# A change to a kernel

A Trainium2 kernel in raw Bass. Each change is traced through the code before it is run; then its result is given, and at the end why.

## The inputs

From the reference program:

~~~python
D_MODEL = 1024
BATCH = 1
SEQ = 1024
DEPTH = 1
GLA_HEADS = 4
GLA_KEY_DIM = D_MODEL // 2
GLA_VALUE_DIM = D_MODEL
GLA_HEAD_K = GLA_KEY_DIM // GLA_HEADS
GLA_HEAD_V = GLA_VALUE_DIM // GLA_HEADS
GATE_RANK = 16
GATE_NORMALIZER = 16.0
CHUNK = 64
POOL_GROUPS = 4
POOL_WIDTH = D_MODEL // 2
POOL_GROUP_W = POOL_WIDTH // POOL_GROUPS
POOL_OUT_GROUP_W = D_MODEL // POOL_GROUPS
POOL_WINDOWS = (2, 4, 8, 16)
N_BRANCHES = 2
D_FF = -(-8 * D_MODEL // (3 * 256)) * 256
IN_WIDTH = 2 * GLA_KEY_DIM + 2 * GLA_VALUE_DIM + 2 * GATE_RANK + POOL_WIDTH + N_BRANCHES * D_MODEL
EPS = 1e-6
ML_HEADS = 4
ML_QK = 64
ML_V = 128
ML_CONV = 4
ML_CHUNK = 64
MLA_HEADS = 8
MLA_NOPE = 64
MLA_ROPE = 32
MLA_V = 64
MLA_Q_RANK = 256
MLA_KV_RANK = 128
ROPE_THETA = 10000.0
Q_BLOCK = 128
D_FF_2 = 4 * D_MODEL
ML_WIDTH = ML_HEADS * ML_V
MLA_WIDTH = MLA_HEADS * MLA_V
MIX_WIDTH = ML_WIDTH + MLA_WIDTH
QK_COLS = 2 * ML_HEADS * ML_QK
GATE_COLS = 2 * ML_HEADS
_drawn_inputs = setup_inputs
def setup_inputs(seed=0):
    out = dict(first_inputs(seed))
    for name, value in second_inputs(seed + 1).items():
        if name != "x":
            out[name + "_2"] = value
    return out
def setup_inputs(seed=0):
    import zlib
    import numpy as np
    out = dict(_drawn_inputs(seed))
    spreads = {}
    factors = {'b_decay_fwd': 3.6,
     'b_decay_bwd': 3.493,
     'conv_b_2': 23.009,
     'q_norm_2': 6.955,
     'kv_norm_2': 4.3,
     'ml_head_norm_2': 8.0}
    for name, (base, spread) in spreads.items():
        noise = np.random.default_rng([zlib.crc32(name.encode()), seed]).standard_normal(out[name].shape)
        drawn = base * np.exp(spread * noise) if base else spread * noise
        out[name] = jnp.asarray(drawn.astype(out[name].dtype))
    for name, factor in factors.items():
        out[name] = (out[name] * factor).astype(out[name].dtype)
    return out
~~~

## The kernel

This version passes the check below. Parts that the changes do not touch are left out, as marked.

~~~python
import itertools
from contextlib import ExitStack
import concourse.bass as bass
from concourse import mybir
ALU = mybir.AluOpType
ACT = mybir.ActivationFunctionType
AX = mybir.AxisListType
F32 = mybir.dt.float32
F32R = mybir.dt.float32r
I32 = mybir.dt.int32
BF16 = mybir.dt.bfloat16
P = 128
D = 1024
T = 1024
KT = D // P
HALF = 512
# ... lines 17 to 21 left out
BIG = 3.0e38
# ... lines 23 to 47 left out
for _i, (_name, _n) in enumerate(NORMS):
# ... lines 49 to 78 left out
AT = {pr: m for m, pr in enumerate(SEQ)}
OUTS_OF_PAIR = ("u2", "u3", "22", "11", "21", "12")
POSTS = [(0, "u2"), (1, "u2")] + [(p, what) for p in range(2) for what in OUTS_OF_PAIR[1:]]
POSTS += [(p, what) for p in range(2, N_PAIR) for what in OUTS_OF_PAIR]
POST_AT = {pw: n for n, pw in enumerate(POSTS)}
# ... lines 84 to 92 left out
    for first, versions, at, free in ((0, (1, 2, 3), [order.index(r) for r in range(7)], 7),
                                      (P2, (4, 5, 6, 7), [5, 1, 2, 0, 4, 3, 6], 7)):
# ... lines 95 to 109 left out
def posted(p, what):
    return POST_AT[p, what] + 1
# ... lines 112 to 132 left out
SEMS = ("p_norm pt_out w_hi w_split unit_done sq_done sq_added norm_sum norm_mean rstd_ready hi_ready lo_ready "
        "consts_ready vec_loaded vec_t xt_tr cols_ready xt_ev x_spilled gla_loaded "
        "qk_loaded v_loaded r_loaded wup_zero z_ready vt_ready sc_ready kdt_ready kv_ready "
        "o_ready o_sum o_stored z_log vtok_ready e_ready sc_fwd kdtok_ready osq_ready r_silu o_rstd o_hi "
        "rmask_ready z_min la_ready b_step dec_ready qk_weighted sc_tile state_step o_norm o_gate "
        "o_lo wpool_loaded u_loaded yb_ready gates_sig merged_hi pool_consts pool_step "
        "pooled_ready merged_lo yb_scaled merged_ready g_again h_times y_made fin_done "
        "mla_loaded latent_hi rope_sin kr_copied vh_tok p_ready mixa_hi ang_step "
        "latent_lo cs_moved lat_loaded side_sq lat_sum lat_mean lat_rstd lat_normed q_copied q_a q_rope rs_inv mixa_lo s_stat "
        "vh_t s_ready pt_ready pv_ready gates_loaded conv_loaded mv_loaded om_loaded "
        "f_log mq_stored  qk_back w_summed num_copied den_ready hsq_sum conv_silu mv_tok om_sig st_exp h_sq h_rstd mixm_hi ml_consts w_ready "
        "m_step g_step conv_step st_w h_step mixm_lo am_t mv_t st_ready ho_ready "
        "y_scaled x_added out_t out_ev x3_turned x3_out").split()
PAIRED = ("x_loaded o_back gab_loaded  r_stored stored unit_out w_landed x_back x1_spilled").split()
LATER = {"sw_sum": ("z_log", 24), "sw_hi": ("e_ready", 32), "sw_lo": ("state_step", 56),
         "s_product": ("kv_ready", 16), "s_first": ("kdtok_ready", 8), "s_post": ("qk_weighted", 32),
         "s_pre": ("b_step", 24), "b_hi": ("vtok_ready", 8), "b_lo": ("la_ready", 8), "t_made": ("dec_ready", 8),
# ... lines 150 to 156 stand in the diff
OPERANDS = (("r_loaded", 64), ("v_loaded", 64), ("qk_loaded", 128), ("o_stored", 96), ("u_loaded", 64),
            ("gla_loaded", 48), ("wpool_loaded", 16))
ROWS_LATER = (("conv_loaded", 16), ("mla_loaded", 32))
ODD_HEADS = (("merged_hi", 8), ("merged_lo", 8))
X1_BACK = (("sc_fwd", 4), ("sc_tile", 4), ("vt_ready", 8), ("o_ready", 8))
# ... lines 162 to 165 left out
def two_block_kernel(nc, A, out):
    ctx = ExitStack()
    def dram(name, shape):
        return nc.dram_tensor(name, shape, F32, kind="Internal").ap()
# ... lines 170 to 192 left out
    with ctx:
        def sb(name, shape, dt=F32, c=ctx):
            return c.enter_context(nc.sbuf_tensor(name, shape, dt))
        S = {n: ctx.enter_context(nc.semaphore(n)) for n in SEMS}
# ... lines 197 to 202 left out
        def count(name, *v):
            if name in ("op_landed", "x1_back"):
                return S[name][v[0]], (OPERANDS if name == "op_landed" else X1_BACK)[v[0]][1] + v[1]
            if len(v) == 2:
                return S[name][v[0]], LATER_PAIRED[name][1][v[0]] + v[1]
            return S[name], LATER[name][1] + v[0]
# ... lines 209 to 215 left out
        PS = [ctx.enter_context(nc.psum_tensor(f"ps{i}", [P, T], F32)) for i in range(4)]
# ... lines 217 to 223 left out
        ident = sb("ident", [P, P])
        ones = sb("ones", [P, P])
        maskb = sb("maskb", [P, P])
        negm = sb("negm", [P, P])
        cols = sb("cols", [P, NVEC])
        small = sb("small", [P, 64])
# ... lines 230 to 264 left out
        with ExitStack() as s:
            kT = sb("kT", [P, 8, T], F32, s)
            Vt = sb("Vt", [P, C, 8, 64], F32, s)
            x4 = sb("x4", [P, 4, T], F32, s)
# ... lines 269 to 280 left out
        def at(name, shape, kb, dt=F32):
            return nc.alloc_sbuf_tensor_at(name, shape, dt, offset=LEFT + int(kb * KB))
        LEFT = 16512
        R0 = 75.5
        ophi = [at(f"op_hi{r}", [P, 4, HALF], R0 + 16 * r, F32R) for r in range(8)]
        oplo = [at(f"op_lo{r}", [P, 4, HALF], R0 + 16 * r + 8, F32R) for r in range(8)]
        fresh = [at(f"op_raw{r}", [P, 4, HALF], R0 + 16 * r + 8) for r in range(8)]
        ophi3 = [at(f"op3_hi{r}", [P, 3, HALF], R0 + 16 * r, F32R) for r in range(8)]
        oplo3 = [at(f"op3_lo{r}", [P, 3, HALF], R0 + 16 * r + 6, F32R) for r in range(8)]
        fresh3 = [at(f"op3_raw{r}", [P, 3, HALF], R0 + 16 * r + 6) for r in range(8)]
        first_block = at("first_block", [P, 4, HALF], R0 + 112)
        s4_first, p6_first = at("sw_sum4", [P, 4 * P], R0 + 98), at("s_p6", [P, HALF], R0 + 112)
# ... lines 293 to 296 left out
        sums_at = {0: (68, R0 + 122, R0 + 120), 1: (R0 + 112, R0 + 114, R0 + 116),
                   P2: (R0 + 120, R0 + 122, R0 + 124), None: (64, 66, 68)}
        wsums_ = {q: [at(f"sw_sum{q}_{i}", [P, 4 * P], kb) for i, kb in enumerate(kbs)] for q, kbs in sums_at.items()}
        first_, u2a, u2b, u3_ = [at(f"s_{n}", [P, HALF], kb) for n, kb in
                                 (("p0", R0 + 128), ("u2", R0 + 130), ("u2_of_1", R0 + 118), ("u3", 70))]
# ... lines 302 to 304 left out
        sqa, sqb_, ssqA, ssqB = [at(n, [P, T], R0 + kb) for n, kb in
                                 (("sq_a", 32), ("sq_b", 36), ("sq_sum_a", 40), ("sq_sum_b", 28))]
        raw_in2, whi_in2, wlo_in2 = (at("w_raw_in2", [P, KT * P], R0 + 12), at("w_hi_in2", [P, KT * P], R0 + 60, F32R),
                                     at("w_lo_in2", [P, KT * P], R0 + 44, F32R))
        g1hi, g1lo = at("g1hi", [P, KT, T], R0 + 64, F32R), at("g1lo", [P, KT, T], R0 + 96, F32R)
        negg = emcol[:, 0:KT]
        sqe, ssqe = at("sq_end", [P, 2, T], R0), at("sq_sum_end", [P, T], R0 + 8)
# ... lines 312 to 317 stand in the diff
        O_ORDER = (0, 1, 2, 3, 4, 6, 7, 5)
        gq, gk, gv, gr = acc[:, 0, :], acc[:, 1, :], acc[:, 2:4, :], acc[:, 4:6, :]
        rmask, bm = acc[:, 6, :], acc[:, 7, :]
        lrT = ssq[0:32, :]
        block = ctx.enter_context(nc.Block())
# ... lines 323 to 338 left out
        def split_head(pool, h, i):
# ... lines 340 to 348 left out
            pool.tensor_tensor(hi, r, ones[:, 0:1].to_broadcast([P, nk * P]), ALU.mult).then_inc(S["w_hi"], 1)
# ... lines 350 to 354 left out
        def split_unit(pool, u, nk=KT, pieces=1):
# ... lines 356 to 360 left out
            for s in cuts:
                ins = pool.tensor_tensor(whi[:, u.par, s], raw[:, u.par, s], ones[:, 0:1].to_broadcast([P, n]), ALU.mult)
# ... lines 363 to 375 left out
        def mm_unit(pe, u, xhi, xlo, nk=KT, wait_k=None, pair=None, to=None, ks=None, w=None, begin=True, end=True,
# ... lines 377 to 385 left out
            for k in ks:
# ... lines 387 to 389 left out
                for n, (w, x) in enumerate(((w_h, xhi), (w_h, xlo), (w_l, xhi))):
# ... lines 391 to 414 left out
        def sum_tokens(pe, pair, tiles):
            for c in range(C):
                for k, src in enumerate(tiles):
                    mm = pe.matmul(PS[pair][:, c * P:(c + 1) * P], src[:, c * P:(c + 1) * P], ones[:, :],
                                   start=(k == 0), stop=(k == len(tiles) - 1))
            return mm
        def spread_tokens(pe, pair, diagonal):
            for b in range(2):
                mm = pe.matmul(PS[pair][:, b * HALF:(b + 1) * HALF], ones[:, :],
                               diagonal[:, b * HALF:(b + 1) * HALF], start=True, stop=True)
            return mm
        def diagonal(dve, out, i):
            return dve.tensor_tensor(by_tile(out), ident[:, :].rearrange("p (o t) -> p o t", o=1)
# ... lines 428 to 434 left out
        def norm_mean(dve, name, nk, ps=2):
# ... lines 436 to 440 left out
            dve.reciprocal(tok(0), tok(0)).then_inc(S["norm_mean"], 1)
# ... lines 442 to 448 left out
        def scale_hi(act, k, src, g, hi):
            act.activation(hi[:, k, :], src, ACT.Copy, scale=g).then_inc(S["hi_ready"], 1)
# ... lines 451 to 475 left out
        def store_dve(dve, u, first, before, pair=None):
# ... lines 477 to 493 left out
        def start_pool(pool):
            pool.memset(ident[:, :], 0.0).then_inc(S["consts_ready"], 1)
            pool.memset(ones[:, :], 1.0).then_inc(S["consts_ready"], 1)
            pool.memset(maskb[:, :], 1.0).then_inc(S["consts_ready"], 1)
            pool.memset(negm[:, :], 0.0).then_inc(S["consts_ready"], 1)
            pool.wait_ge(S["consts_ready"], 4)
            pool.affine_select(out=ident[:, :], in_=ident[:, :], compare_op=ALU.not_equal, fill=1.0, base=0,
                               pattern=[[-1, P]], channel_multiplier=1).then_inc(S["consts_ready"], 1)
            pool.affine_select(out=maskb[:, :], in_=maskb[:, :], compare_op=ALU.is_gt, fill=0.0, base=0,
                               pattern=[[-1, P]], channel_multiplier=1).then_inc(S["consts_ready"], 1)
            pool.affine_select(out=negm[:, :], in_=negm[:, :], compare_op=ALU.is_ge, fill=-BIG, base=0,
                               pattern=[[-1, P]], channel_multiplier=1).then_inc(S["consts_ready"], 1)
# ... lines 506 to 518 left out
        def start_pe(pe):
            pe.wait_ge(S["consts_ready"], N_CONST)
            for h in range(2):
                if h == 1:
                    pe.wait_ge(S["vec_loaded"], 16 * len(VEC_ROWS))
                    pe.transpose(PS[2][:, 0:NVEC], vrow[0:NVEC, :], ident[0:NVEC, 0:NVEC]).then_inc(S["vec_t"], 1)
                pe.wait_ge(S["x_loaded"][h], 16)
                for k in range(KT):
# ... lines 527 to 530 left out
                    for c in range(4):
                        tr = pe.transpose(bank[:, c * P:(c + 1) * P],
                                          xin[:, 4 * h + c, k * P:(k + 1) * P], ident[:, :])
                    tr.then_inc(S["xt_tr"], 1)
# ... lines 535 to 647 left out
        def gla_pe(pe):
# ... lines 649 to 659 left out
            def turn_v(h):
# ... lines 661 to 663 left out
                for half in range(2):
# ... lines 665 to 669 left out
                    for c in range(4):
                        for e in range(2):
                            tr = pe.transpose(PS[2 + half][:, c * 256 + e * P:c * 256 + (e + 1) * P],
                                              gv[:, e, (4 * half + c) * P:(4 * half + c + 1) * P], ident[:, :])
                    tr.then_inc(S["vt_ready"], 1)
# ... lines 675 to 686 left out
            def turn_k(h, d):
# ... lines 688 to 692 left out
                for c in range(C):
                    tr = pe.transpose(PS[2][:, c * P:(c + 1) * P], kd[:, c * P:(c + 1) * P], ident[:, :])
                tr.then_inc(S["kdt_ready"], 1)
            def keys_values(h, d):
                pe.wait_ge(S["kdtok_ready"], 2 * h + d + 1)
                for i, c in enumerate(order(d)[:C - 1]):
# ... lines 699 to 703 left out
            def output(h):
# ... lines 705 to 707 left out
                for e in range(2):
                    for c in range(C):
# ... lines 710 to 715 left out
                        for i, (w, x) in enumerate(terms):
                            mm = pe.matmul(o, w, x, start=(i == 0), stop=(i == len(terms) - 1))
                    mm.then_inc(S["o_ready"], 1)
            def square_sum(h):
# ... lines 720 to 723 left out
                sum_tokens(pe, 3, [mn]).then_inc(S["o_sum"], 1)
            def spread_norm(h):
                pe.wait_ge(S["o_norm"], 4 * h + 4)
                spread_tokens(pe, 3, mn).then_inc(S["o_sum"], 1)
# ... lines 728 to 768 left out
        def gla_act(act):
# ... lines 770 to 774 left out
            def gate_log(h, d):
                n = 2 * h + d
                bias = col("b_decay_bwd" if d else "b_decay_fwd", h)
# ... lines 778 to 780 left out
                act.activation(lt[:, :], PS[3 - 2 * d][:, :], ACT.Abs, bias=bias).then_inc(S["z_log"], 1)
                act.wait_ge(S["z_log"], 3 * n + 1)
                act.activation(lt[:, :], lt[:, :], ACT.Exp, scale=-1.0).then_inc(S["z_log"], 1)
                act.wait_ge(S["z_log"], 3 * n + 2)
                act.activation(lt[:, :], lt[:, :], ACT.Ln, bias=1.0).then_inc(S["z_log"], 1)
            for h in range(GH):
                for d in range(2):
# ... lines 788 to 790 left out
                    for i, (ready, src, scale) in enumerate(
# ... lines 792 to 798 left out
                        act.activation(Ering[m % 2], src[:, :], ACT.Exp, scale=scale).then_inc(S["e_ready"], 1)
# ... lines 800 to 833 left out
                act.wait_ge(S["o_sum"], 2 * h + 2)
                act.activation(mn[:, :], PS[3][:, :], ACT.Sqrt).then_inc(S["o_rstd"], 1)
        def gla_dve(dve):
# ... lines 837 to 868 left out
            for h in range(GH):
                for d in range(2):
# ... lines 871 to 883 left out
                    dve.tensor_copy(small[:, 40:40 + C].rearrange("p (c o) -> p c o", o=1),
# ... lines 885 to 920 left out
                    for i in range(C - 1):
# ... lines 922 to 928 left out
                        else:
                            dve.wait_ge(S["state_step"], (C - 1) * n + i)
                            ins = dve.scalar_tensor_tensor(
                                out=St[:, d, od[i + 1], :], in0=St[:, d, od[i], :],
                                scalar=small[:, 40 + od[i]:41 + od[i]], in1=kv, op0=ALU.mult, op1=ALU.add)
# ... lines 934 to 942 left out
                dve.wait_ge(S["o_sum"], 2 * h + 1)
# ... lines 944 to 946 left out
                dve.reciprocal(tok(0), tok(0)).then_inc(S["o_norm"], 1)
# ... lines 948 to 995 left out
        def merge_pe(pe):
# ... lines 997 to 1004 left out
            def yb(j):
# ... lines 1006 to 1011 left out
                if j >= 2:
                    pe.wait_ge(S["yb_scaled"], j - 1)
# ... lines 1014 to 1039 left out
        def merge_dve(dve):
# ... lines 1041 to 1047 left out
            def pool(g):
# ... lines 1049 to 1066 left out
                for n, (t, count) in enumerate(edges):
# ... lines 1068 to 1076 left out
            for j in range(KT):
# ... lines 1078 to 1088 left out
                dve.scalar_tensor_tensor(out=b, in0=yb_bank(j)[:, :], scalar=col("pool_scale", j), in1=b,
                                         op0=ALU.mult, op1=ALU.mult).then_inc(S["yb_scaled"], 1)
                dve.wait_ge(S["unit_out"][u.par], u.nth())
                dve.wait_ge(S["yb_scaled"], j + 1)
# ... lines 1093 to 1116 left out
        def wo_pe(pe):
            for j in range(KT):
                u = Step(U_WO + j)
                if j < 2:
                    pe.wait_ge(S["yb_scaled"], KT - 1 + j)
# ... lines 1122 to 1127 left out
        def made(what, k):
            return MADE.index((what, k)) + 1
# ... lines 1130 to 1135 left out
        def wo_act(act):
            for k in range(KT):
# ... lines 1138 to 1142 left out
                act.activation(hi_of(0, 0 if k < 4 else 4)[:, k % 4, :], acc[:, k, H1], ACT.Copy, scale=gain1(k))\
# ... lines 1144 to 1150 left out
                if k < 4:
                    act.wait_ge(*count("t_made", made("d", k)))
                    act.activation(hi_of(0, 3)[:, k, :], acc[:, k, H1], ACT.Copy, scale=negg[:, k:k + 1])\
# ... lines 1154 to 1159 left out
        def y_act(act, k):
# ... lines 1161 to 1165 left out
            act.activation(y_of(k), acc[:, 4 + k, H2], ACT.Copy, scale=gain1(4 + k)).then_inc(S["y_made"], 1)
# ... lines 1167 to 1230 left out
        def t34_lo(dve, i, k):
            r, what = ((2, "T3"), (5, "T4"))[i]
            dve.wait_ge(*count("t_hi", 8 + 4 * i + k + 1))
            dve.wait_ge(*count("t_made", made(what, k)))
            dve.tensor_tensor(lo_of(0, r)[:, k, :], fresh_of(0, r)[:, k, :], hi_of(0, r)[:, k, :].bitcast(F32),
                              ALU.subtract).then_inc(S["t_lo"], 1)
        def t34_hi(act, i, k):
            r, what = ((2, "T3"), (5, "T4"))[i]
            act.wait_ge(*count("t_made", made(what, k)))
# ... lines 1240 to 1244 left out
        def f1_sp(sp):
            for p in range(P2):
# ... lines 1247 to 1261 left out
                if p == P1O + 1:
                    sp.wait_ge(*count("hid_stored", 0, 32 * ((N_HID1 + 1) // 2)))
                    for n, k in enumerate((1, 3)):
# ... lines 1265 to 1288 left out
        def f1_pe(pe):
# ... lines 1290 to 1295 left out
            for c in range(C):
                mm = pe.matmul(SUMS1[:, c, :], ssq[:, c * P:(c + 1) * P], ones[:, 0:P // 2], start=True, stop=True)
# ... lines 1298 to 1301 left out
            for b in range(2):
                mm = pe.matmul(SPREAD1[b], ones[:, :], ssq[:, b * HALF:(b + 1) * HALF], start=True, stop=True)
# ... lines 1304 to 1361 left out
        def gate_post(dve, p, what):
            i = p // 2
            n, t = {"22": (6, H2), "11": (0, H1), "21": (4, H1), "12": (3, H2)}[what]
            if what == "11":
# ... lines 1366 to 1368 left out
            post_sum(dve, p, what, hidden(i, n))
            dve.wait_ge(*count("s_post", posted(p, what)))
# ... lines 1371 to 1375 left out
        def up_post(dve, p, what):
            i = p // 2
            n, x, at = {"22": (6, 1, 1), "11": (0, None, 2), "21": (4, 2, 3), "12": (3, 5, 4)}[what]
            if what == "11":
# ... lines 1380 to 1383 left out
            post_sum(dve, p, what, hidden(i, x))
            dve.wait_ge(*count("s_post", posted(p, what)))
# ... lines 1386 to 1393 left out
        def mean1_dve(dve):
# ... lines 1395 to 1398 left out
            dve.reciprocal(tok(0), tok(0)).then_inc(S["norm_mean"], 1)
            dve.wait_ge(S["norm_mean"], 3 * n - 1)
            diagonal(dve, ssq[:, :], 0).then_inc(S["norm_mean"], 1)
        def f1_dve(dve):
# ... lines 1403 to 1426 left out
            for what in OUTS_OF_PAIR[2:]:
                gate_post(dve, 0, what)
            post_u3(dve, 1)
            for which, what in enumerate(OUTS_OF_PAIR[2:]):
                gate_again(dve, 0, which)
                up_post(dve, 1, what)
# ... lines 1433 to 1441 left out
        def f1_in_dve(dve, p):
# ... lines 1443 to 1460 left out
            for n, what in enumerate(OUTS_OF_PAIR[2:]):
                if gate:
                    gate_post(dve, p, what)
                else:
                    up_post(dve, p, what)
# ... lines 1466 to 1472 left out
        def fin_squares(act, n):
# ... lines 1474 to 1478 left out
            act.activation(sqb_[:, :], acc[:, k, :], ACT.Square, scale=col("norm_final", k))\
               .then_inc(S["side_sq"], 1)
        def fin_hi(act, n):
# ... lines 1482 to 1484 left out
            act.activation(g1hi[:, k, :], acc[:, k, :], ACT.Copy, scale=gg[:, k:k + 1]).then_inc(S["hi_ready"], 1)
# ... lines 1486 to 1514 left out
        def in2_weights_pool(pool, i):
            u = Step(U_IN2 + i)
            if i == 0:
                pool.wait_ge(S["w_landed"][u.par], u.landed())
                pool.tensor_tensor(whi_in2[:, :], raw_in2[:, :], ones[:, 0:1].to_broadcast([P, KT * P]), ALU.mult)\
# ... lines 1520 to 1538 left out
        def fin_means(dve):
# ... lines 1540 to 1546 left out
            dve.reciprocal(tok(1), tok(1)).then_inc(S["fin_done"], 1)
# ... lines 1548 to 1563 left out
        def in2_sp(sp):
            for j, t in enumerate(IN2_ORDER):
# ... lines 1566 to 1592 left out
            return ALL_IN[(U_IN2 + j) % 2] + 16 * (j // 2 + 1)
        def in2_pool(pool):
            for j in range(N_IN2):
                if j >= 2:
                    split_unit(pool, Step(U_IN2 + j))
# ... lines 1598 to 1603 stand in the diff
                if j == 0:
                    mm_unit(pe, Step(U_IN2), g1hi, g1lo, ks=FIN, w=(whi_in2, wlo_in2), wait_k=lambda k:
                            pe.wait_ge(S["lo_ready"], OPERAND["mix2"] + FIN.index(k) + 1))
                else:
                    mm_unit(pe, Step(U_IN2 + j), g1hi, g1lo,
# ... lines 1609 to 1611 left out
                if j == 8:
                    pe.wait_ge(S["g_step"], 3 * C - 1)
                    pe.wait_ge(S["rstd_ready"], NORM_AT["mix2"] + 1)
                    for w, row in enumerate((arow, mrow)):
                        for i in range(C):
                            tr = pe.transpose(PS[2][:, 32 * w + 4 * i:32 * w + 4 * i + 4],
                                              row[:, i * P:(i + 1) * P], ident[0:4, 0:4])
                    tr.then_inc(S["am_t"], 1)
# ... lines 1620 to 1627 left out
        def in2_act(act):
            for j in range(N_IN2):
# ... lines 1630 to 1635 left out
                if j == 8:
                    act.wait_ge(S["am_t"], 1)
                    act.activation(acol, PS[2][:, 0:32], ACT.Copy)
                    act.activation(emcol[:, :], PS[2][:, 32:64], ACT.Exp, scale=-1.0)
# ... lines 1640 to 1649 left out
                if j == 12:
                    for k in range(3):
                        act.wait_ge(S["lat_normed"], k + 1)
                        gain = col("q_norm_2", k) if k < 2 else col("kv_norm_2", 0)
                        act.activation(m2hi[:, k, :], lat[:, k, :], ACT.Copy, scale=gain)\
# ... lines 1655 to 1696 left out
        acol = small[:, 0:32]
        cq = acc[:, 3:7, :]
        RP = slice(64, 128)
        NOPE, RO, SW = slice(0, 64), slice(64, 96), slice(96, 128)
        CS, CSQ, KR, KROPE = acc[RP, 0, :], acc[RP, 1, :], acc[RP, 2, :], acc[RO, 7, :]
        ptab = small[:, 36:39]
# ... lines 1703 to 1705 left out
        def angles(dve, part):
# ... lines 1707 to 1719 left out
            for i, part in enumerate(TWO_PI):
# ... lines 1721 to 1727 left out
        def lat_means(dve):
            for i, n in enumerate((2, 1)):
# ... lines 1730 to 1733 left out
                dve.reciprocal(tok(i), tok(i)).then_inc(S["lat_mean"], 1)
# ... lines 1735 to 1745 left out
        def gates_sp(sp):
# ... lines 1747 to 1752 left out
            sp.dma_start(small[0:4, 60:61], A["b_gates_2"][:, 0:4].rearrange("a h -> h a"))\
              .then_inc(S["gates_loaded"], 16)
            sp.dma_start(small[0:4, 61:62], A["b_gates_2"][:, 4:8].rearrange("a h -> h a"))\
# ... lines 1756 to 1761 left out
        def gates_act(act):
            act.wait_ge(S["gates_loaded"], 64)
            bf = small[0:4, 61:62]
            act.activation(lf, fz, ACT.Abs, bias=bf).then_inc(S["f_log"], 1)
            act.wait_ge(S["f_log"], 1)
            act.activation(lf, lf, ACT.Exp, scale=-1.0).then_inc(S["f_log"], 1)
            act.wait_ge(S["f_log"], 2)
            act.activation(lf, lf, ACT.Ln, bias=1.0).then_inc(S["f_log"], 1)
        def gates_dve(dve):
            dve.wait_ge(S["gates_loaded"], 64)
            bi, bf = small[0:4, 60:61], small[0:4, 61:62]
# ... lines 1773 to 1796 left out
        def conv_dve(dve, t):
            dve.wait_ge(S["ml_consts"], 1)
# ... lines 1799 to 1805 left out
                dve.wait_ge(S["conv_step"], 4 * t + k + 1)
                dve.scalar_tensor_tensor(out=cq[:, t, :], in0=cb[:, t, k:k + T],
                                         scalar=col("conv_w_2", 4 * k + t), in1=cq[:, t, :],
                                         op0=ALU.mult, op1=ALU.add).then_inc(S["conv_step"], 1)
        ROT, VTH = x4[:, 0, :], x4[:, 3, :]
# ... lines 1811 to 1817 stand in the diff
            for h in range(8):
                q0 = h * 96
                load_head(sp, h, 0, [
                    (0, 96, w_uq[:, :, q0:q0 + 96]), (96, 112, w_uq[:, :, q0 + 80:q0 + 96]),
                    (112, 128, w_uq[:, :, q0 + 64:q0 + 80])])
# ... lines 1823 to 1835 left out
        def vt_act(act, h):
            act.wait_ge(S["vh_t"], h + 1)
            act.activation(Vt[:, :, h, :], turned_values(h).rearrange("p (c e) -> p c e", c=C), ACT.Copy)\
               .then_inc(S["vh_tok"], 1)
        def mla_act(act):
            act.wait_ge(S["unit_done"], U_QKV)
            act.wait_ge(S["cs_moved"], 1)
            for h in range(8):
                uq, uk = Step(U_QKV + 2 * h), Step(U_QKV + 2 * h + 1)
                if h == 3:
                    act.wait_ge(S["mq_stored"], 64)
# ... lines 1847 to 1853 stand in the diff
                    act.wait_ge(S["vh_t"], h)
                act.activation(VTH[RP, :], PS[uk.par][RP, :], ACT.Copy).then_inc(S["unit_out"][uk.par], 1)
                if h:
                    vt_act(act, h - 1)
# ... lines 1858 to 1868 stand in the diff
                    mixa(act, 2 * (n // 16))
                if n % 16 == 3 and n > 16:
                    mixa(act, 2 * (n // 16) - 1)
                if 50 <= n < 58 and n % 4 in (2, 3):
                    head_hi(act, (n - 50) // 4, n % 2)
                if n >= 58 and n < 62:
# ... lines 1875 to 1881 stand in the diff
            act.wait_ge(S["pt_ready"], n + 1)
            if n >= 4:
                act.wait_ge(S["pv_ready"], n - 3)
            act.activation(turned_p[n % 4][:, 0:N], PS[2][:, 0:N], ACT.Copy).then_inc(S["pt_out"], 1)
        def half_of(q):
# ... lines 1887 to 1897 left out
        def mla_dve(dve):
# ... lines 1899 to 1902 left out
            for h in range(8):
# ... lines 1904 to 1906 left out
                if h:
                    dve.wait_ge(S["q_rope"], h)
                if h == 7:
                    dve.wait_ge(S["kr_copied"], 16)
                dve.tensor_tensor(qT[RO, h, :], q[RO, :], ROT[RO, :], ALU.mult).then_inc(S["q_a"], 1)
                dve.wait_ge(S["q_copied"], h + 1)
                dve.tensor_tensor(x4[RO, 1, :], q[SW, :], ROT[SW, :], ALU.mult).then_inc(S["unit_out"][uq.par], 1)
                dve.wait_ge(S["unit_out"][uq.par], uq.nth())
                dve.wait_ge(S["q_a"], h + 1)
                dve.tensor_tensor(qT[RO, h, :], qT[RO, h, :], x4[RO, 1, :], ALU.add).then_inc(S["q_rope"], 1)
# ... lines 1917 to 1935 stand in the diff
                    mixa_low(dve, 2 * (n // 16))
                if n % 16 == 4 and n > 16:
                    mixa_low(dve, 2 * (n // 16) - 1)
                if 54 <= n < 58:
                    mask_dve(dve, n - 54)
# ... lines 1941 to 1943 left out
        def mla_pe(pe):
            def turn_values(h):
# ... lines 1946 to 1951 left out
                for c in range(C):
                    tr = pe.transpose(turned_values(h)[:, c * 64:(c + 1) * 64], VTH[RP, c * P:(c + 1) * P],
                                      ident[RP, RP])
                tr.then_inc(S["vh_t"], 1)
# ... lines 1956 to 1962 left out
                    turn_values(h - 1)
                mm_unit(pe, Step(U_QKV + 2 * h + 1), m2hi[:, 2:3, :], m2lo[:, 2:3, :], 1, w=head_weights(h, 1))
            def scores(n):
                h, i = NQ[n]
                N = (i + 1) * P
# ... lines 1968 to 1974 stand in the diff
                                   kT[0:96, h, b:b + w], start=True, stop=True)
                mm.then_inc(S["s_ready"], 1)
            def turn(n):
                pe.wait_ge(S["p_norm"], n + 1)
# ... lines 1979 to 1985 stand in the diff
                if m == 0:
                    pe.wait_ge(S["vh_tok"], 8)
                if a and i in (0, 4):
                    pe.wait_ge(S["mixa_lo"], 2 * a - (1, 0)[i // 4])
                pe.wait_ge(S["pt_out"], 2 * m + 2)
                for j in range(i + 1):
                    for s in range(2):
                        mm = pe.matmul(PS[3][64 * s:64 * s + 64, i * P:(i + 1) * P], Vt[:, j, 2 * a + s, :],
                                       turned_p[(2 * m + s) % 4][:, j * P:(j + 1) * P], start=(j == 0), stop=(j == i))
# ... lines 1995 to 2025 left out
        head_q = [stage[:, 0, :], ssq[:, :]] + [at(f"head_q{h}", [P, T], kb)[:, :] for h, kb in ((2, 179.5), (3, 187.5))]
        head_k = [stage[:, 1, :], rstd[:, :]] + [at(f"head_k{h}", [P, T], kb)[:, :] for h, kb in ((2, 183.5), (3, 191.5))]
# ... lines 2028 to 2031 left out
        k_low = [at(f"k_low{h}", [P, T], kb, F32R) for h, kb in enumerate((60, 68, 183.5, 191.5))]
# ... lines 2033 to 2037 left out
        def head_hi(act, h, i):
            if i == 0:
                act.wait_ge(S["qk_back"], 64 * max(h + 1, 2))
            if h == 2:
                act.wait_ge(*count("qk_low", 4))
            act.activation((q_parts, k_high)[i][h], (head_q, head_k)[i][h], ACT.Copy)\
               .then_inc(count("qk_high", 0)[0], 1)
        def head_lo(dve, h, i):
# ... lines 2046 to 2053 left out
            ins.then_inc(count("qk_low", 0)[0], 1)
# ... lines 2055 to 2110 left out
        def mask_dve(dve, n):
            J = n % C
# ... lines 2113 to 2115 left out
            dve.scalar_tensor_tensor(out=blk, in0=maskb[:, :], scalar=-BIG, in1=blk, op0=ALU.mult, op1=ALU.add)\
               .then_inc(S["w_ready"], 1)
        def log_weight_act(act, n):
            h, J = n // C, n % C
            act.wait_ge(S["w_ready"], n + 1)
            act.activation(erow[n % ER][:, J * P:T], erow[n % ER][:, J * P:T], ACT.Exp,
                           bias=acol[:, 4 * J + h:4 * J + h + 1]).then_inc(S["st_exp"], 1)
# ... lines 2123 to 2150 left out
        def mlstm_pool(pool):
            def add(n):
# ... lines 2153 to 2156 left out
                if J == 0:
                    if h:
                        pool.wait_ge(S["den_ready"], 2 * h)
                    pool.tensor_tensor(wsum[:, :], Wt[:, n % 3, :], ones[:, 0:1].to_broadcast([P, T]), ALU.mult)\
# ... lines 2161 to 2167 left out
        def outputs(dve, h, first, last):
            den, em = column_sums(0), emcol[:, h:32:4].rearrange("p (c o) -> p c o", o=1)
            for step in range(first, last + 1):
# ... lines 2171 to 2178 left out
                if step == 3:
                    ins = dve.reciprocal(tok(0), tok(0))
# ... lines 2181 to 2189 left out
                if step == 7:
                    ins = dve.reciprocal(tok(2), tok(2))
# ... lines 2192 to 2236 left out
                    outputs(dve, h - 1, 10, 11)
                if h and J == 7:
                    low_dve(dve, h - 1)
            outputs(dve, 3, 1, HS)
            low_dve(dve, 3)
# ... lines 2242 to 2248 stand in the diff
                pe.wait_ge(S["h_step"], HS * (h - 2) + 10)
            for c in range(C):
                tr = pe.transpose(turned_at(h)[:, c * P:(c + 1) * P], vTm[:, c * P:(c + 1) * P], ident[:, :])
            tr.then_inc(S["mv_t"], 1)
# ... lines 2253 to 2259 stand in the diff
                pe.wait_ge(S["mv_tok"], 1)
            if n >= 2:
                pe.wait_ge(S["st_w"], n - 1)
            b = slice(J * P, (J + 1) * P)
            parts = [(a, e) for a, e in ((J * P, HALF), (max(J * P, HALF), T)) if a < e]
# ... lines 2265 to 2271 left out
        def sum_columns(pe, i, src, half):
            for c in range(4 * half, 4 * half + 4):
                mm = pe.matmul(column_sums(i)[:, c, :], src[:, c * P:(c + 1) * P], ones[:, 0:1], start=True, stop=True)
# ... lines 2275 to 2318 left out
        xrh = [at("x_back_first", [P, KT, HALF], R0 + 112), at("x_back_last", [P, KT, HALF], R0 + 96)]
        sq_ring = [[at(f"sq_first{i}", [P, HALF], R0 + 128 + 2 * i) for i in range(2)],
                   [at(f"sq_last{i}", [P, HALF], R0 + 48 + 2 * i) for i in range(2)]]
        xt = [[stage[:, i, HALF:T] for i in range(2)],
              [at(f"x_turned{i}", [P, HALF], R0 + kb)[:, :] for i, kb in enumerate((32, 34, 36, 38, 52, 54, 0, 126))]]
        def step_of(t, n):
            return KT * t + n
        def wo2_sp(sp):
            sp.wait_ge(S["st_ready"], NS)
            sp.dma_start(xrh[0][:, :, :], tile_of(x2_d, 0, KT)[:, :, HT[0]]).then_inc(S["x_back"][0], 16)
            for n, (j, t) in enumerate(TILES2):
# ... lines 2330 to 2335 left out
        def wo2_pe(pe):
            def late(k):
# ... lines 2338 to 2361 left out
            mm_unit(pe, first, m2hi, m2lo, ks=(4, 5, 6, 7, 0, 1, 2), wait_k=late, end=False)
# ... lines 2363 to 2374 left out
        def half_sum(pe, t):
            m = SQ_BASE[PM[t]] + (KT, KT - 2)[t] - 1
            for i, src in enumerate((ssq[:, HT[t]], stage[:, m % 2, 0:HALF])):
                pe.wait_ge(*((S["sq_added"], m), (S["sq_done"], m + 1))[i])
                for c in range(4):
                    mm = pe.matmul(PS[2][:, (4 * t + c) * P:(4 * t + c + 1) * P], src[:, c * P:(c + 1) * P], ones[:, :],
# ... lines 2381 to 2384 left out
        def half_spread(pe, t):
            pe.wait_ge(S["norm_mean"], 3 * (NORM_AT[PM[t]] + 1))
            pe.matmul(PS[2][:, HT[t]], ones[:, :], ssq[:, HT[t]], start=True, stop=True).then_inc(S["norm_sum"], 1)
        def square_sum3(pe, t, n):
# ... lines 2389 to 2392 left out
            for c in range(4):
                mm = pe.matmul(PS[2][:, (4 * t + c) * P:(4 * t + c + 1) * P], src[:, c * P:(c + 1) * P], ones[:, :],
                               start=(n == 0 and c == 0), stop=(n == KT - 1), skip_group_check=True)
            mm.then_inc(S["norm_sum"] if (t, n) == (1, KT - 1) else count("x3_summed", 0)[0], 1)
        def x3_turn(pe, t, n):
# ... lines 2398 to 2401 left out
            for c in range(4):
                a = t * HALF + c * P
                tr = pe.transpose(PS[3][:, m % 2 * HALF + c * P:m % 2 * HALF + (c + 1) * P],
                                  acc[:, XO[t][n], a:a + P], ident[:, :])
            tr.then_inc(S["x3_turned"], 1)
        def wo2_act(act):
            def tile(n):
# ... lines 2409 to 2421 left out
                act.activation(acc[:, j, a], PS[u.par][:, a], ACT.Copy, scale=col("norm_post_mix_2", j))\
# ... lines 2423 to 2426 left out
            def block(k):
                act.wait_ge(S["x_added"], k + 1)
                act.activation(hi_of(P2, 0 if k < 4 else 4)[:, k % 4, :], acc[:, k, HT[0]], ACT.Copy, scale=col(G3, k))\
                   .then_inc(S["b_hi"], 1)
                if k < 4:
                    act.activation(first_block[:, k, :], acc[:, k, HT[0]], ACT.Copy, scale=col(G3, k))
# ... lines 2433 to 2447 left out
            def seventh(k):
                act.wait_ge(S["x_added"], step_of(1, 2 * k + 2))
                act.activation(fresh_of(P2, 6)[:, k, :], acc[:, 4 + k, HT[1]], ACT.Copy, scale=col(G3, 4 + k))\
# ... lines 2451 to 2488 left out
        def wo2_dve(dve):
# ... lines 2490 to 2495 left out
            def mean(t):
# ... lines 2497 to 2503 left out
                dve.reciprocal(tok(0)[:, c, :], tok(0)[:, c, :]).then_inc(S["norm_mean"], 1)
                dve.wait_ge(S["norm_mean"], 3 * n - 1)
                dve.tensor_tensor(by_tile(ssq[:, :])[:, c, :],
                                  ident[:, :].rearrange("p (o t) -> p o t", o=1).to_broadcast([P, 4, P]),
# ... lines 2508 to 2608 left out
        def pair_weights(sp, p):
# ... lines 2610 to 2616 left out
            for i, c0 in enumerate(cols_):
# ... lines 2618 to 2746 left out
        def product(pe, m):
# ... lines 2748 to 2760 left out
            for k in range(n):
                wh, wl = wshi[ring(m)][:, k * P:(k + 1) * P], wslo[ring(m)][:, k * P:(k + 1) * P]
                for i, (w, x) in enumerate(((wh, hi), (wh, lo), (wl, hi))):
# ... lines 2764 to 2783 left out
        def post_sum(dve, p, what, out):
            r, u = {"22": (3, u3_), "21": (5, u2_of(p)), "12": (6, p6_first if p == P2 else u2_of(p))}[what]
            dve.wait_ge(*count("s_product", done(p, r)))
            if (p, what) == (P2, "12"):
                dve.wait_ge(*count2("b_lo", 9))
            dve.wait_ge(*count("s_post", posted(p, "u3" if what == "22" else "u2")))
# ... lines 2790 to 3031 left out
        def output_dve(dve, p):
# ... lines 3033 to 3038 left out
            def pre(tile, half, src, what):
                dve.wait_ge(*count("s_post", posted(p, what)))
# ... lines 3041 to 3120 left out
        def end_squares(act, p):
            t = p - N_PAIR + 4
            act.wait_ge(*count("s_post", posted(p, "12")))
            for i, k in enumerate(OUT2[t]):
# ... lines 3125 to 3127 left out
            for k in OUT2[t]:
                act.wait_ge(S["sq_done"], POST + 2 * t + 2)
                act.activation(acc[:, k, :], acc[:, k, :], ACT.Copy, scale=col("norm_post_mlp_2", k))\
# ... lines 3131 to 3141 left out
        def end_turn(pe, n):
# ... lines 3143 to 3148 left out
            for c in range(C):
                tr = pe.transpose(PS[n % 2][:, c * P:(c + 1) * P], src[:, c * P:(c + 1) * P], ident[:, :])
            tr.then_inc(S["out_t"], 1)
# ... lines 3152 to 3168 left out
        def end_block_act(act, i):
# ... lines 3170 to 3172 left out
            act.activation(acc[:, k, HT[h]], acc[:, k, HT[h]], ACT.Copy, scale=col("norm_post_mlp_2", k))\
# ... lines 3174 to 3185 left out
        def end_turn_block(pe, i):
# ... lines 3187 to 3190 left out
            for c in range(4):
                tr = pe.transpose(PS[b][:, (4 * h + c) * P:(4 * h + c + 1) * P],
                                  block_gained(i)[:, c * P:(c + 1) * P], ident[:, :])
            tr.then_inc(S["out_t"], 1)
# ... lines 3195 to 3199 left out
        def end_sum(pe, h):
            pe.wait_ge(S["sq_added"], POST + 8)
            pe.wait_ge(*count("s_post", posted(P2_LAST, "11")))
            for n, src in enumerate((ssqe[:, HT[h]], block_square(2 + h))):
                if n:
                    pe.wait_ge(S["sq_done"], POST + 9 + h)
                for c in range(4):
                    mm = pe.matmul(PS[2][:, (4 * h + c) * P:(4 * h + c + 1) * P], src[:, c * P:(c + 1) * P], ones[:, :],
# ... lines 3208 to 3213 left out
        def end_scale(dve, h):
# ... lines 3215 to 3220 left out
            dve.reciprocal(s, s).then_inc(S["norm_mean"], 1)
# ... lines 3222 to 3361 left out
    shape, dtype = OUTS[0]
# ... lines 3363 to 3366 left out
~~~

## The check

Each version is built for the chip and then run in the instruction-level simulator with its race detector on. The run must end, and the outputs must be finite and agree with the reference within bounds. A version can fail by a data race, a semaphore race, a deadlock, NaN or inf, wrong values, a read of memory that it has not written, or a refusal by the build. The simulator fills memory that was never written with NaN and refuses most reads of bytes that still belong to an earlier tile.

## Change 1, to the kernel above

~~~diff
--- before.py
+++ after.py
@@ -150,7 +150,7 @@
          "t_hi": ("osq_ready", 8), "t_lo": ("z_min", 8), "h_floor": ("o_norm", 16), "h_square": ("gates_sig", 16),
          "h_mixed": ("o_gate", 16), "op_hi": ("o_hi", 8), "op_lo": ("o_lo", 8), "y_gained": ("sc_ready", 8),
          "out_row": ("kdt_ready", 8), "x3_squared": ("g_step", 24), "x3_summed": ("conv_step", 16), "qk_high": ("yb_ready", 8),
-         "qk_low": ("yb_scaled", 8), "s_masked": ("o_sum", 8),
+         "qk_low": ("yb_scaled", 8),
          "x3_last_spilled": ("mv_loaded", 64)}
 LATER_PAIRED = {"sw_landed": ("gab_loaded", (128, 128)), "hid_stored": ("o_back", (80, 16)),
                 "x3_back": ("x_loaded", (16, 16)), "x3_spilled": ("x1_spilled", (64, 64))}
@@ -312,6 +312,7 @@
         ytok = at("y_turned", [P, KT, C, P], R0 + 48)
         x3t = at("x_by_token", [P, C, T], R0 + 96)
         orow = at("out_rows", [P, 4, T], R0 + 80)
+        mask_row = at("mask_row", [P, T], R0 + 128)
         ylast = at("y_last", [P, 2, HALF], R0 + 16)
         o_tile = [kd[:, :], kdtok[:, :, :].rearrange("p c t -> p (c t)")]
         oback = [acc[:, a, :] for a in (0, 1, 2, 3, 6, 7)] + o_tile
@@ -1598,6 +1599,11 @@
                 if j == 2:
                     pool.wait_ge(S["unit_done"], U_IN2 + 2)
                     pool.memset(cb[:, :, 0:3], 0.0).then_inc(S["ml_consts"], 1)
+                    pool.memset(mask_row[:, :], 0.0).then_inc(S["ml_consts"], 1)
+                    pool.wait_ge(S["ml_consts"], 2)
+                    last = mask_row[:, T - P:T]
+                    pool.affine_select(out=last, in_=last, compare_op=ALU.is_ge, fill=-BIG, base=0,
+                                       pattern=[[-1, P]], channel_multiplier=1).then_inc(S["ml_consts"], 1)
         def in2_pe(pe):
             pe.wait_ge(*count("s_post", posted(P1_LAST - 1, "12")))
             for j in range(N_IN2):
@@ -1811,7 +1817,7 @@
         QK_SCALE = 96.0 ** -0.5
         qT = acc
         NQ = [(2 * a + s, i) for a in range(4) for i in range(C) for s in range(2)]
-        turned_p = [x4[:, 2, :], x4[:, 3, :]] + [at(f"p_turned{n}", [P, T], kb)[:, :] for n, kb in ((2, 107.5), (3, 111.5))]
+        turned_p = [at(f"p_turned{n}", [P, T], kb)[:, :] for n, kb in enumerate((75.03125, 107.5, 79.03125, 111.5))]
         def q_bank(h):
             return PS[h % 2 * 2]
         def mla_sp(sp):
@@ -1847,7 +1853,7 @@
                 act.wait_ge(S["unit_done"], uq.times(1, 1))
                 act.activation(qT[NOPE, h, :], q_bank(h)[NOPE, :], ACT.Copy).then_inc(S["q_copied"], 1)
                 if h == 7:
-                    act.activation(small[:, 44:45], ones[:, 0:1], ACT.Exp)
+                    act.activation(small[:, 52:53], ones[:, 0:1], ACT.Exp)
                 act.wait_ge(S["unit_done"], uk.times(1, 1))
                 act.activation(kT[NOPE, h, :], PS[uk.par][NOPE, :], ACT.Copy)
                 if h:
@@ -1858,11 +1864,9 @@
             vt_act(act, 7)
             for n, (h, i) in enumerate(NQ):
                 N = (i + 1) * P
-                act.wait_ge(S["s_stat"], 2 * n + 2)
-                if n >= 2:
-                    act.wait_ge(S["pt_ready"], n - 1)
-                act.activation(x4[:, n % 2, 0:N], PS[n % 2][:, 0:N], ACT.Exp, bias=sm(n, 1), scale=QK_SCALE,
-                               accum_out=sm(n, 2)).then_inc(S["p_ready"], 1)
+                act.wait_ge(S["s_stat"], n + 1)
+                act.activation(x4[:, n % 4, 0:N], x4[:, n % 4, 0:N], ACT.Exp, bias=sm(n, 0), scale=-1.0,
+                               accum_out=sm(n, 1)).then_inc(S["p_ready"], 1)
                 if n:
                     pt_copy(act, n - 1)
                 if n % 16 == 11:
@@ -1875,7 +1879,7 @@
                     log_weight_act(act, n - 58)
             pt_copy(act, 63)
         def sm(n, what):
-            c = 40 + 5 * (n % 2) + what
+            c = 40 + 3 * (n % 4) + what
             return small[:, c:c + 1]
         def pt_copy(act, n):
             N = (NQ[n][1] + 1) * P
@@ -1917,19 +1921,20 @@
             def normalise(n):
                 N = (NQ[n][1] + 1) * P
                 dve.wait_ge(S["p_ready"], n + 1)
-                dve.reciprocal(sm(n, 3), sm(n, 2)).then_inc(S["rs_inv"], 1)
+                dve.reciprocal(sm(n, 2), sm(n, 1)).then_inc(S["rs_inv"], 1)
                 dve.wait_ge(S["rs_inv"], n + 1)
-                dve.tensor_scalar(x4[:, n % 2, 0:N], x4[:, n % 2, 0:N], sm(n, 3), None, ALU.mult)\
+                dve.tensor_scalar(x4[:, n % 4, 0:N], x4[:, n % 4, 0:N], sm(n, 2), None, ALU.mult)\
                    .then_inc(S["p_norm"], 1)
+            dve.wait_ge(S["ml_consts"], 3)
             for n, (h, i) in enumerate(NQ):
                 N = (i + 1) * P
                 dve.wait_ge(S["s_ready"], n + 1)
-                late = PS[n % 2][:, N - P:N]
-                dve.tensor_tensor(late, late, negm[:, :], ALU.add).then_inc(S["s_masked"], 1)
-                dve.wait_ge(*count("s_masked", n + 1))
-                dve.tensor_reduce(sm(n, 0), PS[n % 2][:, 0:N], AX.X, ALU.max).then_inc(S["s_stat"], 1)
-                dve.wait_ge(S["s_stat"], 2 * n + 1)
-                dve.tensor_scalar(sm(n, 1), sm(n, 0), -QK_SCALE, None, ALU.mult).then_inc(S["s_stat"], 1)
+                if n == 3:
+                    dve.wait_ge(S["vh_t"], 8)
+                if n >= 4:
+                    dve.wait_ge(S["pt_ready"], n - 3)
+                dve.tensor_tensor_reduce(x4[:, n % 4, 0:N], PS[n % 2][:, 0:N], mask_row[:, T - N:T], -QK_SCALE, BIG,
+                                         ALU.add, ALU.min, sm(n, 0)).then_inc(S["s_stat"], 1)
                 if n:
                     normalise(n - 1)
                 if n % 16 == 12:
@@ -1968,7 +1973,7 @@
                 if i == 0:
                     pe.wait_ge(S["q_rope"], h + 1)
                 if n >= 2:
-                    pe.wait_ge(S["p_ready"], n - 1)
+                    pe.wait_ge(S["s_stat"], n - 1)
                 for b in range(0, N, HALF):
                     w = min(HALF, N - b)
                     mm = pe.matmul(PS[n % 2][:, b:b + w], qT[0:96, h, i * P:(i + 1) * P],
@@ -1979,7 +1984,7 @@
                 if n:
                     pe.wait_ge(S["pt_out"], n)
                 for j in range(NQ[n][1] + 1):
-                    tr = pe.transpose(PS[2][:, j * P:(j + 1) * P], x4[:, n % 2, j * P:(j + 1) * P], ident[:, :])
+                    tr = pe.transpose(PS[2][:, j * P:(j + 1) * P], x4[:, n % 4, j * P:(j + 1) * P], ident[:, :])
                 tr.then_inc(S["pt_ready"], 1)
             def values(m):
                 a, i = m // C, m % C
@@ -2242,7 +2247,7 @@
         def turn_v(pe, h):
             pe.wait_ge(S["mv_loaded"], 16 * (h + 1))
             if h == 0:
-                pe.wait_ge(S["p_ready"], 64)
+                pe.wait_ge(S["s_stat"], 64)
             if h == 1:
                 pe.wait_ge(S["mixa_lo"], 8)
             if h >= 2:
@@ -2253,7 +2258,7 @@
         def weight_scores(pe, n):
             h, J = n // C, n % C
             if n == 0:
-                pe.wait_ge(S["p_ready"], 63)
+                pe.wait_ge(S["s_stat"], 63)
             if J == 0:
                 pe.wait_ge(*count("qk_low", 2 * h + 2))
             if n == 1:
~~~

### Trace

1. Diff, hunk by hunk.
 - `LATER` loses `s_masked`, the alias on `o_sum`.
 - `mask_row` [P, T] F32 appears at R0+128.
 - `in2_pool`, j == 2: memset and `affine_select` on `mask_row`, `ml_consts` ends at 3.
 - `turned_p` goes from x4[2], x4[3], 107.5, 111.5 to 75.03125, 107.5, 79.03125, 111.5 KB.
 - The dummy Exp writes `small` column 52, was 44.
 - ACT Exp works in place on x4[n%4], scale -1.0, and waits `s_stat` n+1.
 - `sm` uses columns 40 + 3(n%4) + what.
 - DVE: mask add, max and scaling become one `tensor_tensor_reduce`; `normalise` moves to x4[n%4].
 - PE: `scores`, `turn_v` and `weight_scores` wait on `s_stat`; `turn` reads x4[n%4].

2. Arithmetic. Is the softmax the same? The new instruction gives y = -QK_SCALE*(s + mask), with the minimum from BIG in `sm(n, 0)`. That minimum is -QK_SCALE*max. Exp computes exp(-y + min) = exp(QK_SCALE*(s - max)). A masked element has s - 3e38, finite, and y near 3.06e37 at QK_SCALE = 0.102, so Exp gives 0. The diagonal is always kept, so the sum is at least one positive term. No NaN or inf arises. The positional order scale, initial value, op0, op1, accumulator fits the values passed; the Trainium skill does not say the builder's signature.

3. Mask contents. `affine_select` with `is_ge`, pattern -1, multiplier 1 keeps p - j >= 0, exactly as for `negm`. For n=0, N=128, the slice is columns 896..1023, the masked block. For i=3, N=512, it is 512..1023: 384 zeros then the block. For i=7 it is the full row. The diagonal block lands last every time.

4. Operand legality. in0 is PSUM and in1 is SBUF, so only one tensor input is from PSUM, as the Trainium skill's PSUM page requires. The output is SBUF, and both start at partition 0. N is at most 1024 floats. Legal by those rules.

5. Space for `mask_row`. LEFT + 203.5 KB = 16512 + 208384 = 224896; plus 4096 is 228992, below 229376. It fits. It shares bytes with `s_p0` (R0+128) and `s_u2` (R0+130). `g1lo` ends at R0+96+32 = R0+128 exactly. `x_back_first` also ends at R0+128.

6. Can the memset hit live `first_` or `u2a`? Pool waits `S["unit_done"], U_IN2 + 2`. Unit 0 of this phase consumes every k in `FIN`, through `lo_ready` up to the last tile. Those tiles are the finished residual, which depends on the last pair's posts. So the reads of `first_` and `u2a` appear to precede it, though the output code is partly left out. Afterwards `sq_first` reuses the bytes in wo2, after the attention results are consumed. Another user between j=2 and n=63 would stand in omitted allocations; none is printed.

7. Pool increments. memset of `cb` gives 1, memset of `mask_row` gives 2, the select gives 3. `conv_dve` waits 1. Could the second memset supply it? Each Q7 core takes instructions in order, so all cores finish the first before all finish the second. The select reads after `wait_ge(S["ml_consts"], 2)`. DVE waits 3 before its loop. Both waits hold.

8. First writes to the x4 tiles.
 - n=0 writes x4[0], which was `ROT`. Its last readers were DVE products at h=7, followed by `q_a` 8 and `unit_out` waits.
 - n=1 writes x4[1], scratch read by the last DVE add. No printed wait on `q_rope` 8 stands between. This is write after read on the same strict FIFO engine, with TTR 0 in between; the read stream of the earlier add precedes the later write. The skill's warning concerns read after write, which this is not.
 - n=3 writes x4[3], which is `VTH`, read by PE for head 7; `dve.wait_ge(S["vh_t"], 8)` closes it.
 - x4[2] shows no printed reader in this phase; earlier code wrote it from ACT at the same point.

9. Ring reuse. At n=4, DVE waits `pt_ready` 1, so turn(0) has read x4[0]. At n=30 it waits 27, covering turn(26), and 30%4 = 26%4. At n=63 it waits 60, covering turn(59). The same chain covers `sm`: turn(n-4) followed `p_norm`, which followed the reciprocal, Exp and accumulator of n-4. ACT's new accumulator write follows `s_stat` n+1, hence that chain too.

10. PSUM release. Exp no longer reads PS; only DVE does. `scores(n)` waits `s_stat` n-1, meaning items 0..n-2 are reduced, so bank pair PS[n%2] is free. n=2 waits 1; n=63 waits 62. `weight_scores(0)` waits 63, so item 62, the last in PS[0], is reduced. `turn_v` waits 64 for item 63. Counts match one increment per item.

11. Data handoffs. Exp(n) waits TTR(n). `normalise(n)` waits `p_ready` n+1, then `rs_inv` n+1 before using the reciprocal. `turn(n)` waits `p_norm` n+1. Every read after write, same engine included, has its wait.

12. Deadlock? DVE at n wants turn(n-4). That needs `p_norm` n-3, given at DVE iteration n-3, and `pt_out` n-4, from ACT after Exp(n-4). ACT's copy of n-5 needs `pv_ready` n-8. None needs TTR(n). At n=3 the `vh_t` 8 wait is already met, since `normalise(0)` followed Exp(0), which follows `vt_act(7)`. No cycle.

13. `turned_p`. Slots 0 and 2 cover 75.03125..83.03125 KB. Who owns those bytes? The allocation is left out. The sizes suggest two 4 KB tiles at the front of a larger buffer, possibly the first two tiles of `m2hi`, but this cannot be confirmed. If so, the last reader is the query unit of head 7, and ACT waited for `unit_done` of it before the loop. The first write is `pt_copy(0)`. Slot reuse is by `if n >= 4: act.wait_ge(S["pv_ready"], n - 3)`, with the same modulus. `values` indexes `turned_p[(2 * m + s) % 4]`, consistent with `pt_copy`.

14. `small` columns: `sm` spans 40..51, the dummy takes 52, `ptab` 36..38, gate biases 60 and 61, `acol` 0..31. No printed overlap among these. Whether `tok` falls here is omitted, but its uses lie outside this loop.

15. Tail of x4. x4[2] is now live until turn(62) and x4[3] until turn(63), where they earlier held `turned_p` for items 60 and 61. A later user of x4 keyed to those older points would race; none is printed.

16. Removed semaphore steps. `s_masked` has no printed wait left; `s_stat` falls from 128 to 64, with all printed waits adapted. `LATER` has no alias on `s_stat` or `ml_consts`.

17. Weighing. No printed line gives a fault. The riskiest accesses are the new absolute addresses, above all 75.03125 KB, and the in-loop one is the DVE write into x4[n%4], closed by `dve.wait_ge(S["pt_ready"], n - 3)`. The forecast is a pass; a data race from an unseen owner of the moved bytes is the leading alternative.

Verdict before the run: it passes the check (chance of passing: 77 in 100).

### Result

The version failed with a data race.

~~~text
RaceCondition: Single-core race (core 0)
WRITE(x4) without proper synchronization with prior op READ(x4) which is DVE instruction #1039, but this WRITE is only synchronized with DVE instructions through #1038.
Prior Instruction I-21545 : DVE TensorTensor wait:S[q_a]>=8 out=[dt.float32@acc_set+531456:[[8192, 32], [1, 1024]]] in=[dt.float32@acc_set+531456:[[8192, 32], [1, 1024]], dt.float32@x4_set+263168:[[4096, 32], [1, 1024]]] op=AluOpType.add  update:S[q_rope]++1
Current Instruction I-21550 : DVE TENSOR_TENSOR_REDUCE_ADD_MIN wait:S[s_ready]>=2 out=[dt.float32@x4_set+1024:[[4096, 128], [1, 128]], dt.float32@small_set+43:[[64, 128], [1, 1]]] in=[dt.float32@ps1_set:[[1024, 128], [1, 128]], dt.float32@mask_row_147_set+896:[[1024, 128], [1, 128]], 300000000000000000000000000000000000000, -0.10206207261596575] isa_opcode=174 verify=True op_name=TENSOR_TENSOR_REDUCE_ADD_MIN rd1_en=True subdim=0 shape=CustomDveShape.TTSS imm2=0.0 row=1 perf_max=0 stateful=False 
~~~

## Why change 1 failed

Another version passed the same check. Against the failing version:

~~~diff
--- before.py
+++ after.py
@@ -1926,6 +1926,7 @@
                 dve.tensor_scalar(x4[:, n % 4, 0:N], x4[:, n % 4, 0:N], sm(n, 2), None, ALU.mult)\
                    .then_inc(S["p_norm"], 1)
             dve.wait_ge(S["ml_consts"], 3)
+            dve.wait_ge(S["q_rope"], 8)
             for n, (h, i) in enumerate(NQ):
                 N = (i + 1) * P
                 dve.wait_ge(S["s_ready"], n + 1)
~~~

At h == 7 the last DVE add reads the scratch row: `dve.tensor_tensor(qT[RO, h, :], qT[RO, h, :], x4[RO, 1, :], ALU.add).then_inc(S["q_rope"], 1)`. It is I-21545, DVE #1039. The changed `dve.tensor_tensor_reduce(x4[:, n % 4, 0:N], ...)` at n=1 writes x4[1], whose partitions include `RO`. It waits for `s_ready` 2; `scores(1)` has h=1 and needs only `q_rope` 2. `normalise(0)` comes after it, so DVE has waited on no completion from #1039 on. DVE is covered through #1038, the product that the `unit_out` wait covers.

The rule, from the message, is that DVE queue order does not order a write behind an earlier DVE read.

The old writer of x4[1] was ACT, which waited `act.wait_ge(S["s_stat"], 2 * n + 2)`, an increment of DVE instructions later than the add.

The added `dve.wait_ge(S["q_rope"], 8)` waits for the add itself and really orders the pair. On trn2 the Trainium skill's held model already orders it: the add outputs at partition 64, so the first later DVE instruction that outputs to SBUF at partition 0, at latest the n=0 reduce, starts only after all earlier Vector work. By that model only the checker objects (not run).

The trace in hindsight. Step 8 stood at the exact pair. It wrote "No printed wait on `q_rope` 8 stands between" and then closed it with "the read stream of the earlier add precedes the later write". That took FIFO issue as completion, and dismissed the hazard because the skill's warning concerns read after write, though the check also judges the reverse order. The printed code showed the missing edge: the new writer is DVE where the old was ACT, `scores(1)` waits `q_rope` 2, and `normalise(n - 1)` follows the reduce. The passing code itself waits on DVE's own semaphores between dependent DVE steps.

Step 17 then left x4[1] out of the ranking and named the wait on `pt_ready`, which starts only at n=4, as closing the x4[n%4] write; it does nothing for n=1. Step 13's guess that 75.03125 KB lies in `m2hi` was not established. The other recounted numbers, such as 228992 bytes and the `s_stat` and `pt_ready` values, stand. The trace named no second fault.

To carry over. When a write moves to DVE and DVE was the engine that last read the same bytes, find a completion wait or an explicit drain covering that read for the first trip of each ring slot; this checker does not accept DVE queue order, and waits that start at a later trip do not help.
